# A change to a kernel

A Trainium2 kernel in raw Bass. Each change is traced through the code before it is run; then its result is given, and at the end why.

## The inputs

From the reference program:

~~~python
D_MODEL = 1024
BATCH = 1
SEQ = 1024
DEPTH = 2
DEC_BATCH = 1
DEC_SEQ = 64
PAST_LEN = 1024
CHUNK = 64
D_MIX = D_MODEL
A_WIDTH = D_MIX // 2
A_BLOCKS = 8
A_BLOCK_W = A_WIDTH // A_BLOCKS
CONV_W = 4
LRU_C = 8.0
B_HEAD_DIM = 64
B_WIDTH = D_MIX // 4
B_HEADS = B_WIDTH // B_HEAD_DIM
IDX_HEADS = 8
IDX_DIM = 32
TOPK_MAX = 256
C_HALF = 32
C_HEAD_DIM = 2 * C_HALF
C_WIDTH = D_MIX // 4
C_HEADS = C_WIDTH // C_HEAD_DIM
Q_BLOCK = 128
EPS = 1e-6
IN_SIZES = (A_WIDTH, A_WIDTH, B_WIDTH, B_WIDTH, B_WIDTH, B_WIDTH, IDX_HEADS * IDX_DIM, IDX_DIM, IDX_HEADS,
            C_WIDTH, C_WIDTH, C_WIDTH, C_WIDTH)
D_IN = sum(IN_SIZES)
kernel_name = 'hybrid_rglru_dsa_diffattn_stream_step'
~~~

The reference program's inputs, by name, type and shape:

~~~text
x_prompt: float32 [1, 1024, 1024]
x_sample: float32 [1, 64, 1024]
cache_a_conv: float32 [2, 1, 3, 512]
state_a_h: float32 [2, 1, 512]
cache_b_k: float32 [2, 1, 1024, 4, 64]
cache_b_v: float32 [2, 1, 1024, 4, 64]
cache_b_kidx: float32 [2, 1, 1024, 32]
cache_c_k: float32 [2, 1, 1024, 4, 64]
cache_c_v: float32 [2, 1, 1024, 4, 64]
norm_pre: float32 [2, 1024]
norm_post: float32 [2, 1024]
w_in: float32 [2, 1024, 3368]
w_out: float32 [2, 1024, 1024]
a_conv_w: float32 [2, 4, 512]
a_conv_b: float32 [2, 512]
a_rg_w: float32 [2, 8, 64, 64]
a_rg_b: float32 [2, 512]
a_in_w: float32 [2, 8, 64, 64]
a_in_b: float32 [2, 512]
a_lambda: float32 [2, 512]
c_lam_q1: float32 [2, 32]
c_lam_k1: float32 [2, 32]
c_lam_q2: float32 [2, 32]
c_lam_k2: float32 [2, 32]
c_subln: float32 [2, 64]
~~~

## The kernel

This version passes the check below. Parts that the changes do not touch are left out, as marked.

~~~python
import concourse.bass as bass
from concourse import mybir
from contextlib import ExitStack
DEPTH = 2
P = 128
DM = 1024
KT = DM // P
NPR, NSA = 1024, 64
N = NPR + NSA
NT = 9
SAMPLE = NT - 1
PAST = 1024
AW = 512
AJ = AW // P
TAPS = 4
AXW = (TAPS - 1) + NPR + (TAPS - 1) + NSA
ACW = AXW - (TAPS - 1)
AS0 = NPR + TAPS - 1
HB, DB = 4, 64
HC, DC = 4, 64
CHALF = 32
HI, DI = 8, 32
TOPK = 256
EPS = 1e-6
LRU_C = 8.0
BW = 256
UW = 256
BANK = 512
LOWEST = -3.4028234663852886e38
MASKED = -1e30
UNITS = ["iq", "ik", "ax0", "ax1", "cq", "bq", "ag0", "ag1", "ck", "bk", "bv", "bg", "cv", "cg"]
RING = 2
C_CONVW, C_CONVB, C_RB, C_IB, C_LAM, C_BUF, C_H0 = 0, 16, 20, 24, 28, 32, 44
C_GPRE, C_INIT, C_LAMV, C_SUB = 48, 56, 58, 58 + 4 * CHALF
C_N = C_SUB + DC
def rows(t):
    return P if t < SAMPLE else NSA
def width(t):
    return P * (t + 1) if t < SAMPLE else PAST + NSA
def pieces(w):
    return [(c, min(BANK, w - c)) for c in range(0, w, BANK)]
def even_pieces(w):
    n = -(-w // BANK)
    return [(w // n * i, BANK * i, w // n) for i in range(n)]
TOKENS = [(0, 384), (384, 384), (768, 320)]
FBANKS = 4
GATE = [(0, 364), (364, 364), (728, 363)]
TMG = [(0, 2), (2, 4), (4, 6), (6, 8), (8, 9)]
GATES_AT = [3, 5, 7, 9]
ROOT_AT = 14
SCORED = [t for t in range(NT) if width(t) > TOPK]
# ... lines 52 to 55 left out
SCW = _at
IXW = SCW // 2 + N
ORDER = [2, SAMPLE, 3, 0, 1, 4, 5, 6, 7]
BITS = 31
SPLITS = [6, 2, BITS - 8]
FIRST_PROJ = 3
BACKLOG = 4
YTR = 2
def units_of(t, kind):
    return 2 if (t, kind) == (SAMPLE, "B") else 4
ATT = [(t, kind, h) for t in ORDER for kind in "CB" for h in range(units_of(t, kind))]
NTH = [ORDER.index(t) for t, _, _ in ATT]
FIRST = [NTH.index(n) for n in range(NT)] + [len(ATT)]
FIRST_B = [FIRST[n] + 4 for n in range(NT)]
def maps_of(i):
    t, kind, _ = ATT[i]
    return 2 if kind == "C" and t != SAMPLE else 1
def last_map(n, kind):
    i = (FIRST_B[n] if kind == "C" else FIRST[n + 1]) - 1
    return ("qk", i, maps_of(i) - 1)
def schedule():
    units = ATT
    steps = []
    waiting = []
    finish = []
    def qk(i):
        return [("qk", i, m) for m in range(maps_of(i))]
    def some_proj():
        if not waiting:
            return []
        n, q = waiting.pop(0)
        return [("proj", n, q)] + ([("square", n)] if q == 3 else [])
    steps += qk(0)
    for i, (t, kind, h) in enumerate(units):
        nk = -(-width(t) // P)
        groups = [("tr", i, g) for g in range(-(-nk // 4))]
        nxt = qk(i + 1) if i + 1 < len(units) else []
        fill = []
        if i >= FIRST[ORDER.index(SAMPLE) + 1] + FIRST_PROJ and (kind == "C" or len(waiting) > BACKLOG):
            fill = some_proj()
        steps += nxt[:1]
        pv = [("pv", i - 1)] if i else []
        if len(groups) == 1:
            steps += pv
        if finish:
            steps.append(("rows", finish.pop(0)))
# ... lines 102 to 104 left out
        if len(groups) > 1:
            steps += pv
        steps += groups[1:]
        n = NTH[i]
        if i - FIRST[n] == YTR and n:
            steps.append(("ytr", n - 1))
            waiting += [(n - 1, q) for q in range(4)]
    steps.append(("pv", len(units) - 1))
    steps += [("rows", n) for n in finish]
    while waiting:
# ... lines 115 to 123 left out
    def mm(u, s, p):
        return [("mm", u, s, p, k) for k in range(KT)]
# ... lines 126 to 130 left out
    def after_piece(done):
        new = []
        if done in GATES_AT:
            j = GATES_AT.index(done)
            new += [("ga", j, g, p) for g in range(2) for p in range(3)]
        if done == ROOT_AT:
            new.append(("root",))
        return new
# ... lines 139 to 166 left out
KPIECES = [(u, s, p) for u in ("ck", "bk") for s in range(2) for p in range(len(TOKENS))]
STAGE = 384
STEPS = schedule()
FRONT = front()
STACKED = [n for n in range(NT) if ORDER[n] != SAMPLE]
PAD_C_AT = [FIRST_B[n] if ORDER[n] != SAMPLE else FIRST[n] + 1 for n in range(NT - 1)] + [None]
MAPS = [s for s in STEPS if s[0] == "qk"]
SLOT = {k: n for n, k in enumerate(MAPS)}
RINGJOB = {k: n for n, k in enumerate([("fm",) + s[1:4] if s[0] == "mm" else s for s in FRONT
                                       if s[0] in ("ga", "tm") or (s[0] == "mm" and s[4] == 0)])}
XJOB = {k: n for n, k in enumerate([s for s in FRONT if s[0] in ("xt", "iw", "iqs", "ix", "ixr")])}
UNIT_END = {u: ("fm", u, 1, 2) for u in UNITS[:10]} | {u: ("tm", u, len(TMG) - 1) for u in UNITS[10:]}
UNIT_END["ik"] = ("fm", "ik", 0, 2)
TJOB = {k: n for n, k in enumerate([s for s in STEPS if s[0] in ("tr", "ytr")])}
def groups_of(i):
    return -(-(-(-width(ATT[i][0]) // P)) // 4)
def build(nc, x0, w_in, acst, gate_w, npost, w_out, ckT, kidxT, vcache,
          y, o_k, o_ik, o_v, o_conv, o_h):
    f32, bf16, i32, u16 = mybir.dt.float32, mybir.dt.bfloat16, mybir.dt.int32, mybir.dt.uint16
    ALU = mybir.AluOpType
    ACT = mybir.ActivationFunctionType
    X = mybir.AxisListType.X
    ctx = ExitStack()
    with ctx:
        f32r = mybir.dt.float32r
        room = [nc.sbuf_base]
        def region(name, cols):
            at = (room[0] + 31) // 32 * 32
            room[0] = at + 4 * cols
            return nc.alloc_sbuf_tensor_at(name, [P, cols], f32, offset=at), at
        def rounded(name, cols, at):
            return nc.alloc_sbuf_tensor_at(name, [P, cols], f32r, offset=at)
        def sb(name, cols, dt=f32):
            at = (room[0] + 31) // 32 * 32
            room[0] = at + cols * (2 if dt == bf16 else 4)
            return nc.alloc_sbuf_tensor_at(name, [P, cols], dt, offset=at)
        r_xn, at_xn = region("r_xn", KT * N)
        r_qk, at_qk = region("r_qk", 8 * N)
        r_vg, at_vg = region("r_vg", NT * DM)
        r_ax, at_ax = region("r_ax", AJ * AXW)
        r_ag, at_ag = region("r_ag", AJ * N)
        r_ix, at_ix = region("r_ix", IXW)
        r_sc, at_sc = region("r_sc", SCW + 64)
        r_w, at_w = region("r_w", RING * KT * UW + 320)
        r_res, at_res = region("r_res", DM)
        r_q0, at_q0 = region("r_q0", DM)
        r_q1, at_q1 = region("r_q1", DM)
        cst = sb("cst", C_N)
        ident = sb("ident", P)
        diagm = sb("diagm", P, bf16)
        diag2 = sb("diag2", P, bf16)
        chunk = sb("chunk", P, bf16)
        mhalf = sb("mhalf", HC)
        selh = rounded("selh", P, (room[0] + 31) // 32 * 32)
        sell = rounded("sell", P, (room[0] + 31) // 32 * 32 + 4 * P)
        room[0] = (room[0] + 31) // 32 * 32 + 8 * P
        sm = sb("sm", 256)
        smi = sb("smi", 32, i32)
        xnT = r_xn[:, :].rearrange("p (k n) -> p k n", k=KT)
        kTc = r_xn[:, 0:4 * PAST].rearrange("p (c n) -> p c n", c=4)
        vc = r_xn[:, 4 * PAST:8 * PAST].rearrange("p (k n) -> p k n", k=8)
        wo = r_xn[:, 0:KT * DM].rearrange("p (k n) -> p k n", k=KT)
        qk = r_qk[:, :].rearrange("p (c n) -> p c n", c=8)
        QK0 = {"cq": 4, "bq": 6}
        vg = r_vg[:, :].rearrange("p (t n) -> p t n", t=NT)
        VG0 = {"bv": 0, "bg": 1, "cv": 2, "cg": 3}
        xt = [r_vg[:, t * DM:(t + 1) * DM] for t in range(NT)]
        xsq = r_qk[:, 4 * N:4 * N + DM]
        rl = [r_vg[:, b * N:(b + 1) * N] for b in range(2)]
        ac = [r_vg[:, j * ACW:(j + 1) * ACW] for j in range(AJ)]
        tw = [r_vg[:, (AJ + j) * ACW:(AJ + j + 1) * ACW] for j in range(AJ)]
        tall = r_vg[:, AJ * ACW:2 * AJ * ACW]
        ax = [r_ax[:, j * AXW:(j + 1) * AXW] for j in range(AJ)]
        yTb = [[vg[:, t, 256 + 512 * (c // 2) + P * (c % 2):256 + 512 * (c // 2) + P * (c % 2) + P]
                for t in range(NT)] for c in range(4)]
        yT4 = r_vg[:, :].rearrange("p (t a b c n) -> p t a b c n", t=NT, a=2, b=2, c=2)
        ag = r_ag[:, :].rearrange("p (j n) -> p j n", j=AJ)
        iks = rounded("iks", N, at_ix)
        ikcs = rounded("ikcs", PAST, at_ix + 4 * N)
        ikf = r_ix[:, N + PAST:2 * N + PAST]
        ikc = r_sc[:, SCW - PAST:SCW]
        iwT = r_sc[0:HI, SCW - PAST - N:SCW - PAST]
        iqs = [rounded("iqs%d" % b, HI * P, at_vg + 4 * (2 * N + b * HI * P)) for b in range(2)]
        iqp = [rounded("iq_" + b, 2 * N, at_qk + 4 * n * 2 * N) for n, b in enumerate(("hi", "lo"))]
        iq3 = [a[:, :].rearrange("p (c n) -> p c n", c=2) for a in iqp]
        iqs4 = [a[:, :].rearrange("p (g c n) -> p g c n", g=4, c=2) for a in iqs]
        kst = {"C": rounded("kst_c", 4 * N, at_qk)[:, :].rearrange("p (h n) -> p h n", h=4),
               "B": rounded("kst_b", 4 * N, at_ax)[:, :].rearrange("p (h n) -> p h n", h=4)}
        qc = [rounded("qc_" + b, 8 * P, at)[:, :].rearrange("p (g m c n) -> p g m c n", g=2, m=2, c=2)
              for b, at in (("hi", at_q0), ("lo", at_q1))]
        qb = [rounded("qb_" + b, 4 * P, at)[:, :].rearrange("p (g c n) -> p g c n", g=2, c=2)
              for b, at in (("hi", at_xn + 4 * KT * DM), ("lo", at_w + 4 * 3904))]
        kraw_st = [r_q1[:, b * STAGE:(b + 1) * STAGE] for b in range(2)]
        klo_st = [rounded("klo%d" % b, STAGE, at_q0 + 4 * b * STAGE) for b in range(2)]
        gpost = r_ix[:, SCW // 2:SCW // 2 + DM]
        xres = r_sc[:, 4 * N:4 * N + DM]
        qsc = r_res[:, 0:8 * NSA].rearrange("p (h c m n) -> p h c m n", h=2, c=2, m=2)
        qsb = r_res[:, 8 * NSA:12 * NSA].rearrange("p (c h n) -> p c h n", c=2, h=2)
        ksn = r_res[:, 12 * NSA:16 * NSA].rearrange("p (c n) -> p c n", c=4)
        ixh = r_ix[:, :].bitcast(bf16)
        unsel = {t: ixh[:, SC0[t]:SC0[t] + width(t)] for t in SCORED}
        eqs = ixh[:, SCW:SCW + N]
        eqn = r_ix[:, :].bitcast(u16)[:, SCW + N:SCW + 2 * N]
        sc = {t: r_sc[:, SC0[t]:SC0[t] + width(t)] for t in SCORED}
        ex = [r_sc[:, b * N:(b + 1) * N] for b in range(4)]
        ring = [r_w[:, b * KT * UW:(b + 1) * KT * UW].rearrange("p (k n) -> p k n", k=KT) for b in range(RING)]
        pT = [r_w[:, b * NT * P:(b + 1) * NT * P].rearrange("p (k n) -> p k n", k=NT) for b in range(2)]
        yt = [r_w[:, 2 * NT * P + b * 512:2 * NT * P + (b + 1) * 512] for b in range(2)]
        ysq = r_w[:, 2 * NT * P + 1024:2 * NT * P + 1024 + DC]
        mixsq = r_w[:, :].bitcast(bf16)[:, 2 * (2 * NT * P + 1024 + DC):2 * (2 * NT * P + 1024 + DC) + DM]
        mixsq2 = mixsq.rearrange("p (s b) -> p s b", s=2)
        wg = r_res[:, :].rearrange("p (j g n) -> p j g n", j=AJ, g=2)
        res = r_res
        res2, gpost2 = (a[:, :].rearrange("p (s b) -> p s b", s=2) for a in (r_res, gpost))
        ssx, rsx = sm[:, 0:NT], sm[:, 16:16 + NT]
        iw = sm[:, 32:32 + NT * HI].rearrange("p (t h) -> p t h", t=NT)
        cnt, need = sm[:, 104:111], sm[:, 112:119]
        sp4, nsp8 = sm[:, 124:128], sm[:, 220:224]
        spt = sm[:, 128:144].rearrange("p (a j) -> p a j", a=4)
        lams = sm[:, 144:148]
        nlam = sm[:, 148:149]
        negm = sm[:, 152:156]
        den = sm[:, 156:160]
        rden = sm[:, 160:164]
        mixc = sm[:, 164:166]
        msc, rsc = sm[:, 168:172], sm[:, 172:176]
        sso, rso = sm[:, 176:178], sm[:, 178:180]
        hl = sm[:, 184:192].rearrange("p (j g) -> p j g", j=AJ)
        cvl = sm[:, 192:216].rearrange("p (j g c) -> p j g c", j=AJ, g=2)
        lamp = sm[:, 216:217]
        v, smask, cb, kb = smi[:, 0:7], smi[:, 7:14], smi[:, 14:21], smi[:, 21:28]
        bits = sb("bits", 32, i32)
        lamjunk = r_q1[:, 0:CHALF]
        sub2 = sb("sub2", DC)
        ps = ctx.enter_context(nc.psum_tensor("ps", [P, 8 * BANK], f32))
        slot_ap = [ps[:, 0:3 * BANK], ps[:, 3 * BANK:6 * BANK]]
        tbank = ps[:, 6 * BANK:7 * BANK]
        obank = ps[:, 7 * BANK:7 * BANK + 2 * DC]
        mixb = ps[:, 2 * BANK:4 * BANK].rearrange("p (s b) -> p s b", s=2)
        SEMS = []
        def sem(name):
            s = ctx.enter_context(nc.semaphore(name))
            SEMS.append(s)
            return s
        ring_filled = [sem("ring_filled%d" % b) for b in range(FBANKS)]
        ring_drained = [sem("ring_drained%d" % b) for b in range(FBANKS)]
        x_filled = [sem("x_filled0"), sem("x_filled1")]
        x_drained = [sem("x_drained0"), sem("x_drained1")]
        filled = [sem("filled_a"), sem("filled_b")]
        drained = [sem("drained_a"), sem("drained_b")]
        t_filled, t_drained = sem("t_filled"), sem("t_drained")
        o_filled, o_drained = sem("o_filled"), sem("o_drained")
        mix_filled, mix_drained = sem("mix_filled"), sem("mix_drained")
        x_in = [sem("x_in%d" % t) for t in range(NT)]
        cst_in, wg_zero, wg_in = sem("cst_in"), sem("wg_zero"), sem("wg_in")
        w_ready = [sem("w_ready0"), sem("w_ready1")]
        ikc_in = sem("ikc_in")
        ss_ready, rs_ready, xs_ready = sem("ss_ready"), sem("rs_ready"), sem("xs_ready")
        rl_used = sem("rl_used")
        pads = sem("pads")
        conv_done, cvl_done = sem("conv_done"), sem("cvl_done")
        sp_e, sp_ready = sem("sp_e"), sem("sp_ready")
        dve_step, pool_step = sem("dve_step"), sem("pool_step")
        tanh_ready, ez_ready, ez1_ready = sem("tanh_ready"), sem("ez_ready"), sem("ez1_ready")
        ikf_ready, high_ready, kc_high, kc_low = sem("ikf_ready"), sem("high_ready"), sem("kc_high"), sem("kc_low")
        kn_low = sem("kn_low")
        qc_hi, qc_lo, qb_hi, qb_lo = sem("qc_hi"), sem("qc_lo"), sem("qb_hi"), sem("qb_lo")
        qc_in, qb_in = sem("qc_in"), sem("qb_in")
        qs_ready, qp_zero = sem("qs_ready"), sem("qp_zero")
        kraw_ready, klo_ready, ksn_ready = sem("kraw_ready"), sem("klo_ready"), sem("ksn_ready")
        k_stored = [sem("k_stored0"), sem("k_stored1")]
        klo_in = [sem("klo_in0"), sem("klo_in1")]
        decay_done, gx_done = sem("decay_done"), sem("gx_done")
        m2_ready, root_ready = sem("m2_ready"), sem("root_ready")
        u_ready, h_ready, ya_ready = sem("u_ready"), sem("h_ready"), sem("ya_ready")
        hl_ready = sem("hl_ready")
        sel_ready = sem("sel_ready")
        lam_s, lam_e, lam_ready = sem("lam_s"), sem("lam_e"), sem("lam_ready")
        negm_ready, comb_ready = sem("negm_ready"), sem("comb_ready")
        yh_ready, y_ready = sem("yh_ready"), sem("y_ready")
        yT_ready = sem("yT_ready")
        sso_ready, rso_ready, res_ready = sem("sso_ready"), sem("rso_ready"), sem("res_ready")
        xres_in = sem("xres_in")
        kc_in, wo_in, gpost_in = sem("kc_in"), sem("wo_in"), sem("gpost_in")
        stored, y_stored, ik_stored = sem("stored"), sem("y_stored"), sem("ik_stored")
        setup = ctx.enter_context(nc.semaphore("setup"))
        bits_made = ctx.enter_context(nc.semaphore("bits_made"))
        diag_made = ctx.enter_context(nc.semaphore("diag_made"))
        with nc.Block() as block:
            @block.vector
            def _(dve):
                for b in range(BITS):
                    ins = nc.vector.memset(sm[:, 224 + b:225 + b], float(2 ** (BITS - 1 - b)))
                ins.then_inc(bits_made, 1)
                dve.wait_ge(bits_made, 1)
                nc.vector.tensor_copy(bits[:, 0:BITS], sm[:, 224:224 + BITS]).then_inc(bits_made, 1)
                dve.wait_ge(setup, 4)
                idr = r_xn[:, 0:P]
                nc.vector.tensor_copy(idr, ident[:, :]).then_inc(setup, 1)
                dve.wait_ge(setup, 5)
                fold = r_xn[:, P:P + DI]
                nc.vector.tensor_tensor(fold, idr[:, 0:DI], idr[:, DI:2 * DI], ALU.add).then_inc(setup, 1)
                dve.wait_ge(setup, 6)
                nc.vector.tensor_tensor(fold, fold, idr[:, 2 * DI:3 * DI], ALU.add).then_inc(setup, 1)
                dve.wait_ge(setup, 7)
                nc.vector.tensor_tensor(fold, fold, idr[:, 3 * DI:4 * DI], ALU.add).then_inc(setup, 1)
                dve.wait_ge(setup, 8)
                for n, m in enumerate((selh, sell)):
                    nc.vector.memset(m[:, :].bitcast(f32), 0.0).then_inc(setup, 1)
                    dve.wait_ge(setup, 9 + 3 * n)
                    for g in (n, n + 2):
                        nc.vector.tensor_copy(m[:, DI * g:DI * (g + 1)], fold).then_inc(setup, 1)
            @block.gpsimd
            def _(pool):
                nc.gpsimd.memset(ident[:, :], 0.0).then_inc(setup, 1)
                nc.gpsimd.memset(diagm[:, :], 0.0).then_inc(setup, 1)
                nc.gpsimd.memset(mhalf[:, :], -0.5)
                nc.gpsimd.memset(chunk[:, :], 0.0).then_inc(setup, 1)
                pool.wait_ge(setup, 3)
                nc.gpsimd.memset(chunk[0:64, 64:128], 1.0)
                nc.gpsimd.affine_select(out=ident[:, :], in_=ident[:, :], compare_op=ALU.not_equal, fill=1.0,
                                        base=0, pattern=[[-1, P]], channel_multiplier=1).then_inc(setup, 1)
                nc.gpsimd.affine_select(out=diagm[:, :], in_=diagm[:, :], compare_op=ALU.not_equal, fill=MASKED,
                                        base=0, pattern=[[-1, P]], channel_multiplier=1).then_inc(diag_made, 1)
                nc.gpsimd.memset(diag2[:, :], 0.0).then_inc(diag_made, 1)
                pool.wait_ge(diag_made, 2)
                for h in range(2):
                    nc.gpsimd.tensor_copy(diag2[0:NSA, NSA * h:NSA * (h + 1)], diagm[0:NSA, 0:NSA])
        def on_slot(key, w=3 * BANK, r=P):
            slot = slot_ap[SLOT[key] % 2][0:r, :]
            if ATT[key[1]][0] != SAMPLE and SLOT[key] % 2:
                slot = slot[:, BANK:]
            return slot[:, 0:min(w, slot.shape[1])]
        def wait_filled(eng, key):
            n = SLOT[key]
            eng.wait_ge(filled[n % 2], n // 2 + 1)
        def wait_drained(eng, key):
            n = SLOT[key]
            eng.wait_ge(drained[n % 2], n // 2 + 1)
        def drains(ins, key):
            return ins.then_inc(drained[SLOT[key] % 2], 1)
        def on_ring(key, w=BANK, r=P):
            b = RINGJOB[key] % FBANKS
            return ps[0:r, BANK * b:BANK * b + w]
        def wait_ring_filled(eng, key):
            n = RINGJOB[key]
            eng.wait_ge(ring_filled[n % FBANKS], n // FBANKS + 1)
        def wait_ring_drained(eng, key):
            n = RINGJOB[key]
            eng.wait_ge(ring_drained[n % FBANKS], n // FBANKS + 1)
        def drains_ring(ins, key):
            return ins.then_inc(ring_drained[RINGJOB[key] % FBANKS], 1)
        def wait_unit(eng, u, s):
            for p in range(len(TOKENS)):
                wait_ring_drained(eng, ("fm", u, s, p))
        def on_x(key, w=2 * BANK, r=P):
            b = FBANKS + 2 * (XJOB[key] % 2)
            return ps[0:r, BANK * b:BANK * b + w]
        def wait_x_filled(eng, key):
            n = XJOB[key]
            eng.wait_ge(x_filled[n % 2], n // 2 + 1)
        def wait_x_drained(eng, key):
            n = XJOB[key]
            eng.wait_ge(x_drained[n % 2], n // 2 + 1)
        def drains_x(ins, key):
            return ins.then_inc(x_drained[XJOB[key] % 2], 1)
        def tokens_ready(eng):
            for key in list(RINGJOB)[-FBANKS:]:
                wait_ring_drained(eng, key)
        def sample_v(kt, kind, h):
            n = 2 * DB if kind == "B" else DB
            col = (0 if kind == "B" else BW) + n * h
            if kt < PAST // P:
                return vc[:, kt, col:col + n], P
            col = {"B": 0, "C": 2}[kind] * BW + n * h
            return vg[0:NSA, SAMPLE, col:col + n], NSA
        def evac_pT(eng, copy, i, g):
            r, w = P, width(ATT[i][0])
            eng.wait_ge(t_filled, TJOB[("tr", i, g)] + 1)
            if i >= 2 and g == 0:
                eng.wait_ge(o_filled, i - 1)
# ... lines 448 to 455 left out
        def combine(dve, link, i, f):
            t, kind, h = ATT[i]
            r, w = P, width(t)
            vec = nc.vector
# ... lines 460 to 477 left out
        def divide(dve, i, link):
            t, kind, h = ATT[i]
            n, r = NTH[i], rows(t)
            vec = nc.vector
# ... lines 482 to 504 left out
        for layer in range(DEPTH):
            x_from = y if layer else x0
            with nc.Block() as block:
                @block.sync
                def _(sp):
                    def load_x(t):
                        r0 = P * t
                        sp.dma_start(xt[t][0:rows(t), :], x_from[r0:r0 + rows(t), :]).then_inc(x_in[t], 16)
                    def load_unit(u):
                        if u >= RING:
                            wait_ring_filled(sp, UNIT_END[UNITS[u - RING]])
                        sp.dma_start(ring[u % RING], w_in[layer, u]).then_inc(w_ready[u % RING], 16)
# ... lines 517 to 548 left out
                    def cross_c(n):
                        r = rows(ORDER[n])
                        for half, ready in zip(qc, (qc_hi, qc_lo)):
                            sp.wait_ge(ready, 4 * STACKED.index(n) + 4)
                            for g in range(2):
                                for m in range(2):
                                    p0, p1 = DB * g + CHALF * m, DB * (1 - g) + CHALF * m
                                    sp.dma_start(half[p1:p1 + CHALF, g, m, :, 0:r].bitcast(f32),
                                                 half[p0:p0 + CHALF, g, m, :, 0:r].bitcast(f32))\
                                      .then_inc(qc_in, 16)
                    def cross_b(n):
                        r = rows(ORDER[n])
                        for half, ready in zip(qb, (qb_hi, qb_lo)):
                            sp.wait_ge(ready, 2 * STACKED.index(n) + 2)
                            for g in range(2):
                                sp.dma_start(half[DB * (1 - g):DB * (2 - g), g, :, 0:r].bitcast(f32),
                                             half[DB * g:DB * (g + 1), g, :, 0:r].bitcast(f32)).then_inc(qb_in, 16)
# ... lines 566 to 581 left out
                    for n, c in enumerate((0, 2)):
                        sp.dma_start(o_v[layer, n, 0:NPR].rearrange("(t p) n -> p t n", p=P),
                                     vg[:, 0:SAMPLE, c * BW:(c + 1) * BW]).then_inc(stored, 16)
                        sp.dma_start(o_v[layer, n, NPR:N], vg[0:NSA, SAMPLE, c * BW:(c + 1) * BW]).then_inc(stored, 16)
                    last = max(i for i, (t, _, _) in enumerate(ATT) if t == SAMPLE)
                    def finish(n):
                        t = ORDER[n]
                        r, r0 = rows(t), P * t
                        if n >= 1:
                            sp.wait_ge(res_ready, n)
                        sp.dma_start(xres[0:r, :], x_from[r0:r0 + r, :]).then_inc(xres_in, 16)
                    def store(n):
                        t = ORDER[n]
                        r, r0 = rows(t), P * t
                        sp.wait_ge(res_ready, n + 1)
                        sp.dma_start(y[r0:r0 + r, :], res[0:r, :]).then_inc(y_stored, 16)
# ... lines 598 to 600 left out
                    for s in STEPS:
                        if s[0] == "qk" and s[2] == 0:
                            n = NTH[s[1]]
                            if s[1] == PAD_C_AT[n] and n + 1 in STACKED:
                                cross_c(n + 1)
                            if s[1] == FIRST[n] and n in STACKED[1:]:
                                cross_b(n)
                        elif s == ("pv", last):
                            sp.wait_ge(o_filled, last + 1)
                            sp.dma_start(wo, w_out[layer]).then_inc(wo_in, 16)
# ... lines 611 to 618 left out
                def _(pool):
                    steps = [0]
                    def link(ins):
                        steps[0] += 1
                        ins.then_inc(pool_step, 1)
                        pool.wait_ge(pool_step, steps[0])
# ... lines 625 to 687 left out
                    def pad_c(n):
                        t, r = ORDER[n], rows(ORDER[n])
                        cols = slice(P * t, P * t + r)
                        if t == SAMPLE:
# ... lines 692 to 717 left out
                    def pad_b(n):
                        t, r = ORDER[n], rows(ORDER[n])
                        cols = slice(P * t, P * t + r)
                        if t == SAMPLE:
# ... lines 722 to 747 left out
                    for s in STEPS:
                        if s[0] == "qk" and s[2] == 0:
                            n = NTH[s[1]]
                            if s[1] == PAD_C_AT[n]:
                                pad_c(n + 1)
                            if s[1] == FIRST[n] and n:
                                pad_b(n)
                        if s[0] == "pv":
                            t, kind, h = ATT[s[1]]
                            if h < units_of(t, kind) - 1:
                                continue
# ... lines 759 to 775 left out
                        elif s[0] == "square":
                            n = s[1]
                            r = rows(ORDER[n])
                            b = n % 2
                            pool.wait_ge(sso_ready, n + 1)
# ... lines 781 to 784 left out
                        elif s[0] == "rows":
                            n = s[1]
                            r = rows(ORDER[n])
                            pool.wait_ge(mix_drained, n + 1)
                            pool.wait_ge(xres_in, 16 * (n + 1))
# ... lines 790 to 792 left out
                def _(act):
# ... lines 794 to 850 left out
                    def weights_out():
                        key = ("iw",)
                        wait_x_filled(act, key)
                        nc.scalar.activation(sm[:, 32:32 + SAMPLE * HI], on_x(key, SAMPLE * HI), ACT.Copy)
                        drains_x(nc.scalar.activation(sm[0:NSA, 32 + SAMPLE * HI:32 + NT * HI],
                                                      on_x(key, NT * HI)[0:NSA, SAMPLE * HI:NT * HI], ACT.Copy), key)
                    def stack_out(t, half):
                        key = ("iqs", t, half)
                        r = rows(t)
                        wait_x_filled(act, key)
                        if t in SCORED[2:] and half == 0:
                            wait_x_filled(act, ("ix", SCORED[SCORED.index(t) - 2], HI - 1))
                        src = on_x(key).rearrange("p (g n) -> p g n", g=2)[:, :, 0:2 * r]\
                            .rearrange("p g (c n) -> p g c n", c=2)
                        drains_x(nc.scalar.activation(iqs4[SCORED.index(t) % 2][:, 2 * half:2 * half + 2, :, 0:r], src,
                                                      ACT.Copy), key)
                    def relu_out(key, n):
# ... lines 868 to 878 left out
                        cn = pcs[0][2]
                        src = on_x(key, 2 * BANK, r).rearrange("p (b n) -> p b n", b=2)[:, 0:len(pcs), 0:cn]
                        dst = rl[n % 2][0:r, 0:w].rearrange("p (b n) -> p b n", b=len(pcs))
                        drains_x(nc.scalar.activation(dst, src, ACT.Relu, scale=scale), key)
# ... lines 883 to 903 left out
                    def rows_out(u, g):
                        key = ("tm", u, g)
                        t0, t1 = TMG[g]
                        wait_ring_filled(act, key)
                        if u == UNITS[10] and g == 0:
                            act.wait_ge(ya_ready, AJ)
                            act.wait_ge(hl_ready, 1)
                        r = rows(t0)
                        c = VG0[u] * BW
                        src = on_ring(key, (t1 - t0) * BW, r).rearrange("p (t n) -> p t n", n=BW)
                        fn = ACT.Silu if u[1] == "g" else ACT.Copy
                        drains_ring(nc.scalar.activation(vg[0:r, t0:t1, c:c + BW], src, fn), key)
# ... lines 916 to 935 left out
                    for s in STEPS:
                        if s[0] == "qk":
                            i, m = s[1], s[2]
                            r, w = P, width(ATT[i][0])
                            c = nmap % 4
                            act.wait_ge(negm_ready, nmap + 1)
                            if i >= 2:
                                last = TJOB[("tr", i - 2, groups_of(i - 2) - 1)]
                                act.wait_ge(t_filled, last + 1)
                            ins = nc.scalar.activation(ex[2 * (i % 2) + m][0:r, 0:w], on_slot(s, w, r), ACT.Exp,
                                                       bias=negm[0:r, c:c + 1], accum_out=den[0:r, c:c + 1])
                            drains(ins, s)
                            nmap += 1
                        elif s[0] == "tr" and ATT[s[1]][1] == "C":
                            i, g = s[1], s[2]
                            evac_pT(act, nc.scalar.copy, i, g)
                        elif s[0] == "ytr":
                            n = s[1]
                            t = ORDER[n]
                            r = rows(t)
                            act.wait_ge(t_filled, TJOB[s] + 1)
# ... lines 957 to 960 left out
                        elif s[0] == "square":
                            n = s[1]
                            r = rows(ORDER[n])
                            act.wait_ge(mix_filled, n + 1)
                            if n >= 1:
# ... lines 966 to 971 left out
                def _(dve):
                    steps = [0]
                    def link(ins):
                        steps[0] += 1
                        ins.then_inc(dve_step, 1)
                        dve.wait_ge(dve_step, steps[0])
# ... lines 978 to 987 left out
                    def scale_x(t):
                        r = rows(t)
                        dve.wait_ge(rs_ready, t + 1)
                        vec.tensor_scalar(xt[t][0:r, :], xt[t][0:r, :], rsx[0:r, t:t + 1], None,
                                          ALU.mult).then_inc(xs_ready, 1)
# ... lines 993 to 1090 left out
                    def count(bound, last_inc):
                        for c, t in enumerate(SCORED):
                            b = bound if isinstance(bound, float) else bound[0:rows(t), c:c + 1]
                            ins = vec.tensor_scalar(unsel[t][0:rows(t), :], sc[t][0:rows(t), :], b, None,
                                                    ALU.is_ge, ALU.add, accum_out=cnt[0:rows(t), c:c + 1])
                        return ins
# ... lines 1097 to 1103 left out
                    def search(first, rounds):
                        for b in range(first, first + rounds):
                            link(count(cb.bitcast(f32), None))
                            link(vec.tensor_scalar(kb, cnt, float(TOPK), float(2 ** (BITS - 1 - b)),
                                                   ALU.is_lt, ALU.mult))
                            if b + 1 < BITS:
                                link(vec.scalar_tensor_tensor(cb, kb, bits[:, b + 1:b + 2], cb,
                                                              ALU.bitwise_or, ALU.bitwise_xor))
                            else:
                                link(vec.tensor_tensor(cb, cb, kb, ALU.bitwise_xor))
# ... lines 1114 to 1155 left out
                    dve.wait_ge(lam_ready, 1)
                    first = {i: MAPS.index(("qk", i, 0)) for i in range(len(ATT))}
                    nmap = 0
                    for s in STEPS:
                        if s[0] == "qk":
                            i, m = s[1], s[2]
                            r, w = P, width(ATT[i][0])
                            c = nmap % 4
                            if m == 0 and i >= 1:
                                combine(dve, link, i - 1, first[i - 1])
                            wait_filled(dve, s)
                            if nmap >= 4:
                                wait_drained(dve, MAPS[nmap - 4])
                            vec.tensor_reduce(negm[0:r, c:c + 1], on_slot(s, w, r), X, ALU.max, negate=True)\
                               .then_inc(negm_ready, 1)
                            nmap += 1
                        elif s[0] == "tr":
                            i, g = s[1], s[2]
                            if g == 0 and i == len(ATT) - 1:
                                combine(dve, link, i, first[i])
                            if ATT[i][1] == "B":
                                evac_pT(dve, vec.tensor_copy, i, g)
                            if g == 0 and i >= 1:
                                divide(dve, i - 1, link)
                        elif s[0] == "pv" and s[1] == len(ATT) - 1:
                            divide(dve, s[1], link)
                        elif s[0] == "rows":
                            n = s[1]
                            r = rows(ORDER[n])
                            dve.wait_ge(rso_ready, n + 1)
                            if n == 0:
# ... lines 1187 to 1189 left out
                            vec.scalar_tensor_tensor(res2[0:r, :, :], mixb[0:r, :, :],
                                                            rso[0:r, n % 2:n % 2 + 1], gpost2[0:r, :, :],
                                                     ALU.mult, ALU.mult).then_inc(mix_drained, 1)
                @block.tensor
                def _(pe):
                    def wait_free(key):
                        n = SLOT[key]
                        if n >= 2:
                            pe.wait_ge(drained[n % 2], n // 2)
                    def fills(ins, key):
                        ins.then_inc(filled[SLOT[key] % 2], 1)
                    def wait_ring_free(key):
                        n = RINGJOB[key]
                        if n >= FBANKS:
                            pe.wait_ge(ring_drained[n % FBANKS], n // FBANKS)
                    def fills_ring(ins, key):
                        ins.then_inc(ring_filled[RINGJOB[key] % FBANKS], 1)
                    def wait_x_free(key):
                        n = XJOB[key]
                        if n >= 2:
                            pe.wait_ge(x_drained[n % 2], n // 2)
                    def fills_x(ins, key):
                        ins.then_inc(x_filled[XJOB[key] % 2], 1)
                    def transpose_x(t):
                        r = rows(t)
                        key = ("xt", t)
                        wait_x_free(key)
                        pe.wait_ge(xs_ready, t + 1)
                        for k in range(KT):
                            ins = nc.tensor.transpose(on_x(key)[:, P * k:P * k + r], xt[t][0:r, P * k:P * (k + 1)],
                                                      ident[0:r, 0:r])
                        fills_x(ins, key)
                    def unit_in(u):
                        n = UNITS.index(u)
                        pe.wait_ge(w_ready[n % RING], 16 * (n // RING + 1))
                        return ring[n % RING]
                    def channels(u, s, p, k):
                        key = ("fm", u, s, p)
                        w = ring[UNITS.index(u) % RING]
                        c0, cn = TOKENS[p]
                        if k == 0:
                            unit_in(u)
                            wait_ring_free(key)
                            if u == "iq":
                                t = min(3 * p + 2, SAMPLE)
                                wait_x_drained(pe, ("xt", t))
                                wait_x_drained(pe, ("xt", t - 1))
                        at = 0 if u != "ik" else DI
                        ins = nc.tensor.matmul(on_ring(key, cn), w[:, k, P * s + at:P * (s + 1) + at],
                                               xnT[:, k, c0:c0 + cn], start=(k == 0), stop=(k == KT - 1))
                        if k == KT - 1:
                            fills_ring(ins, key)
                    def head_weights():
                        key = ("iw",)
                        for p in range(len(TOKENS)):
                            wait_ring_drained(pe, ("fm", "ik", 0, p))
                        wait_x_free(key)
                        for t in range(NT):
                            ins = nc.tensor.transpose(on_x(key)[0:rows(t), HI * t:HI * (t + 1)],
                                                      iwT[:, P * t:P * t + rows(t)], ident[0:HI, 0:HI])
                        fills_x(ins, key)
                    def stack(t, half):
                        key = ("iqs", t, half)
                        r = rows(t)
                        wait_x_free(key)
                        for g in (2 * half, 2 * half + 1):
                            rg = slice(DI * g, DI * (g + 1))
                            b0 = BANK * (g % 2)
                            for n, m in enumerate((selh, sell)):
                                ins = nc.tensor.matmul(on_x(key)[:, b0:b0 + 2 * r], m[rg, :],
                                                       iq3[n][rg, :, P * t:P * t + r], start=(n == 0), stop=(n == 1))
                        fills_x(ins, key)
                    def index(t, h):
                        key = ("ix", t, h)
                        if h == 0:
                            wait_x_drained(pe, ("iqs", t, 0))
                            wait_x_drained(pe, ("iqs", t, 1))
                        wait_x_free(key)
                        q = iqs4[SCORED.index(t) % 2][:, h % 4, h // 4, :]
                        keys = iks if t < SAMPLE else ikcs
                        for c0, b0, cn in even_pieces(min(width(t), PAST)):
                            ins = nc.tensor.matmul(on_x(key)[:, b0:b0 + cn], q, keys[:, c0:c0 + cn], start=True, stop=True)
                        fills_x(ins, key)
                    def index_rest():
                        key = ("ixr",)
                        wait_x_free(key)
                        for h in range(HI):
                            q = iqs4[SCORED.index(SAMPLE) % 2][:, h % 4, h // 4, :]
                            ins = nc.tensor.matmul(on_x(key)[:, NSA * h:NSA * (h + 1)], q, iks[:, NPR:N],
                                                   start=True, stop=True)
                        fills_x(ins, key)
                    def gates(j, g, p):
                        key = ("ga", j, g, p)
                        c0, cn = GATE[p]
                        if (j, g, p) == (0, 0, 0):
                            pe.wait_ge(wg_in, 32)
                        if (g, p) == (0, 0):
                            pe.wait_ge(conv_done, j + 1)
                        wait_ring_free(key)
                        fills_ring(nc.tensor.matmul(on_ring(key, cn), wg[:, j, g, :], ac[j][:, c0:c0 + cn],
                                                    start=True, stop=True), key)
                    def token_rows(u, g):
                        key = ("tm", u, g)
                        t0, t1 = TMG[g]
                        w = unit_in(u)
                        wait_ring_free(key)
                        for t in range(t0, t1):
                            for k in range(KT):
                                ins = nc.tensor.matmul(on_ring(key)[0:rows(t), BW * (t - t0):BW * (t - t0 + 1)],
                                                       xnT[:, k, P * t:P * t + rows(t)], w[:, k, :],
                                                       start=(k == 0), stop=(k == KT - 1))
                        fills_ring(ins, key)
                    for s in FRONT:
                        if s[0] == "xt":
                            transpose_x(s[1])
                        elif s[0] == "mm":
                            channels(s[1], s[2], s[3], s[4])
                        elif s[0] == "iw":
                            head_weights()
                            pe.wait_ge(setup, 14)
                            for key in list(RINGJOB)[:2 * len(TOKENS)]:
                                wait_ring_drained(pe, key)
                            pe.wait_ge(kc_low, 1)
                            pe.wait_ge(kn_low, len(TOKENS))
                        elif s[0] == "iqs":
                            stack(s[1], s[2])
                        elif s[0] == "ix":
                            index(s[1], s[2])
                        elif s[0] == "ixr":
                            index_rest()
                        elif s[0] == "ga":
                            gates(s[1], s[2], s[3])
                        elif s[0] == "tm":
                            token_rows(s[1], s[2])
                    tokens_ready(pe)
                    for b in range(2):
                        pe.wait_ge(klo_in[b], 16 * len(KPIECES))
                    pe.wait_ge(ksn_ready, 4)
                    nqk = 0
                    seen_sample = False
                    for s in STEPS:
                        if s[0] == "qk":
                            i, m = s[1], s[2]
                            t, kind, h = ATT[i]
                            r, w = P, width(t)
                            if t == SAMPLE and not seen_sample:
                                pe.wait_ge(kc_in, 32)
                                seen_sample = True
                            wait_free(s)
                            n = NTH[i]
                            if h == 0 and m == 0:
                                if t == SAMPLE:
                                    pe.wait_ge(qs_ready, 1 if kind == "C" else 2)
                                elif kind == "C":
                                    pe.wait_ge(qc_in, 16 * 8 * (STACKED.index(n) + 1))
                                else:
                                    pe.wait_ge(qb_in, 16 * 4 * (STACKED.index(n) + 1))
                            g, c = h % 2, h // 2 if units_of(t, kind) == 4 else h
                            cc = (2 if kind == "C" else 0) + c
                            masked = unsel.get(t) if kind == "B" else None
                            if masked is not None:
                                pe.wait_ge(sel_ready, SCORED.index(t) + 1)
                            for c0, cn in pieces(w):
                                out = on_slot(s)[0:r, c0:c0 + cn]
                                diag = t < SAMPLE and c0 + cn == w and masked is None
                                more = diag or masked is not None
                                if t == SAMPLE:
                                    q = (qsc[:, g, c, :, :] if kind == "C" else qsb[:, c, :, :])\
                                        .rearrange("p a n -> p (a n)")
                                    keys = kTc[:, cc, c0:c0 + cn] if c0 < PAST else ksn[:, cc, :]
                                    ins = nc.tensor.matmul(out, q, keys, start=True, stop=not more)
                                else:
                                    for n2 in range(2):
                                        q = qc[n2][:, g, m, c, 0:r] if kind == "C" else qb[n2][:, g, c, 0:r]
                                        ins = nc.tensor.matmul(out, q, kst[kind][:, h, c0:c0 + cn], start=(n2 == 0),
                                                               stop=(n2 == 1 and not more))
                                if masked is not None:
                                    ins = nc.tensor.matmul(out, (diagm if t < SAMPLE else diag2)[:, :], masked[:, c0:c0 + cn],
                                                           start=False, stop=True)
                                elif diag:
                                    ins = nc.tensor.matmul(out[:, cn - P:cn], diagm[:, :], chunk[:, :],
                                                           start=False, stop=True)
                            fills(ins, s)
                        elif s[0] == "tr":
                            i, g = s[1], s[2]
                            r, w = P, width(ATT[i][0])
                            n = TJOB[s]
                            if n:
                                pe.wait_ge(t_drained, n)
                            if g == 0:
                                pe.wait_ge(comb_ready, i + 1)
                            for k in range(4 * g, min(4 * g + 4, -(-w // P))):
                                kn = min(P, w - P * k)
                                ins = nc.tensor.transpose(tbank[0:kn, P * (k - 4 * g):P * (k - 4 * g) + r],
                                                          ex[2 * (i % 2)][0:r, P * k:P * k + kn], ident[0:r, 0:r])
                            ins.then_inc(t_filled, 1)
                        elif s[0] == "pv":
                            i = s[1]
                            t, kind, h = ATT[i]
                            r, w = P, width(t)
                            pe.wait_ge(t_drained, TJOB[("tr", i, groups_of(i) - 1)] + 1)
                            if i:
                                pe.wait_ge(o_drained, i)
                            nk = -(-w // P)
                            for k in range(nk):
                                if t < SAMPLE:
                                    c = {"B": 0, "C": 2}[kind] * BW + DB * h
                                    vals, kn = vg[:, k, c:c + DB], P
                                else:
                                    vals, kn = sample_v(k, kind, h)
                                ins = nc.tensor.matmul(obank[0:r, 0:vals.shape[1]], pT[i % 2][0:kn, k, 0:r], vals,
                                                       start=(k == 0), stop=(k == nk - 1))
                            ins.then_inc(o_filled, 1)
                        elif s[0] == "ytr":
                            n = s[1]
                            t = ORDER[n]
                            r = rows(t)
                            pe.wait_ge(t_drained, TJOB[s])
                            pe.wait_ge(y_ready, 2 * n + 2)
                            for c in range(4):
                                ins = nc.tensor.transpose(tbank[:, P * c:P * c + r],
                                                          yt[n % 2][0:r, P * c:P * (c + 1)], ident[0:r, 0:r])
                            ins.then_inc(t_filled, 1)
                        elif s[0] == "proj":
                            n, part = s[1], s[2]
                            t = ORDER[n]
                            r = rows(t)
                            if part == 0:
                                if n:
                                    pe.wait_ge(mix_drained, n)
                                else:
                                    last = FIRST[ORDER.index(SAMPLE) + 1] - 1
                                    wait_drained(pe, ("qk", last, 0))
                                    wait_drained(pe, ("qk", last - 1, 0))
                                pe.wait_ge(t_drained, TJOB[("ytr", n)] + 1)
                            if n == 0 and part == 0:
                                pe.wait_ge(wo_in, 16)
                                pe.wait_ge(ya_ready, AJ)
                            c0, k0 = BANK * (part // 2), KT // 2 * (part % 2)
                            for k in range(k0, k0 + KT // 2):
                                yk = ag[:, k, P * t:P * t + r] if k < AJ else yTb[k - AJ][t][:, 0:r]
                                ins = nc.tensor.matmul(mixb[0:r, part // 2, :], yk, wo[:, k, c0:c0 + BANK],
                                                       start=(k == 0), stop=(k == KT - 1))
                            if part == 3:
# ... lines 1434 to 1437 left out
def kernel(x_prompt, x_sample, cache_a_conv, state_a_h, cache_b_k, cache_b_v, cache_b_kidx, cache_c_k, cache_c_v,
# ... lines 1439 to 1444 left out
    L = DEPTH
# ... lines 1446 to 1453 left out
    def cols(name):
        a, n = col[name]
        return w[..., a:a + n]
# ... lines 1457 to 1464 left out
    def channels(a, n):
        return np.asarray(a).reshape(L, n, AJ, P).transpose(0, 3, 1, 2)
# ... lines 1467 to 1478 left out
    def heads_first(a):
        return np.asarray(a).reshape(L, PAST, 2, P).transpose(0, 3, 2, 1)
# ... lines 1481 to 1496 left out
    args = [nc.dram_tensor(n, a.shape, mybir.dt.float32, kind="ExternalInput").ap() for n, a in arrays.items()]
    args += [nc.dram_tensor(n, s, mybir.dt.float32, kind="ExternalOutput").ap() for n, s in outs.items()]
# ... lines 1499 to 1507 left out
    def group(g):
        s = slice(0, NPR) if g == 0 else slice(NPR, N)
        return [c(o_conv[g]), c(o_h[g]), c(o_k[0][:, None, s]), c(o_v[0][:, None, s]), c(o_ik[:, None, s]),
                c(o_k[1][:, None, s]), c(o_v[1][:, None, s])]
    return tuple([c(y[None, 0:NPR]), c(y[None, NPR:N])] + group(0) + group(1))
~~~

## The check

Each version is built for the chip and then run in the instruction-level simulator with its race detector on. The run must end, and the outputs must be finite and agree with the reference within bounds. A version can fail by a data race, a semaphore race, a deadlock, NaN or inf, wrong values, a read of memory that it has not written, or a refusal by the build. The simulator fills memory that was never written with NaN and refuses most reads of bytes that still belong to an earlier tile. The race detector takes semaphore waits and drains, with what follows from them, as order. Queue order serves between TensorE's matmuls and transposes, except in the row-tile case below; on another engine it does not order a compute instruction's write after an earlier compute instruction's read, whatever the distance. It also counts as data races, when nothing orders them, two engines on one PSUM bank and 32-partition quadrant, reads included; two matmuls from different row tiles of one tiling mode into one bank and quadrant; and two Pool instructions in which different Q7 cores both read or both write the same 16 partitions, the cores being counted from each operand's start partition. A wait on an engine's compute instruction covers its earlier compute instructions. Most reads of SBUF or PSUM bytes last written under another tensor's name are refused, padding included.

## Change 1, to the kernel above

~~~diff
--- before.py
+++ after.py
@@ -302,6 +302,7 @@
         slot_ap = [ps[:, 0:3 * BANK], ps[:, 3 * BANK:6 * BANK]]
         tbank = ps[:, 6 * BANK:7 * BANK]
         obank = ps[:, 7 * BANK:7 * BANK + 2 * DC]
+        unread = ps[:, 7 * BANK + BANK // 2:7 * BANK + BANK // 2 + P]
         mixb = ps[:, 2 * BANK:4 * BANK].rearrange("p (s b) -> p s b", s=2)
         SEMS = []
         def sem(name):
@@ -1325,9 +1326,17 @@
                     for b in range(2):
                         pe.wait_ge(klo_in[b], 16 * len(KPIECES))
                     pe.wait_ge(ksn_ready, 4)
-                    nqk = 0
+                    def keep_busy(n):
+                        for _ in range(n):
+                            nc.tensor.matmul(unread, diagm[:, :], chunk[:, :], start=True, stop=True)
                     seen_sample = False
                     for s in STEPS:
+                        if s[0] == "tr" and s[1] == s[2] == 0:
+                            keep_busy(60)
+                        elif s[0] == "tr" and ATT[s[1]][0] == SAMPLE:
+                            keep_busy(8)
+                        elif s[0] == "pv" and ATT[s[1]][0] == ORDER[0]:
+                            keep_busy(6)
                         if s[0] == "qk":
                             i, m = s[1], s[2]
                             t, kind, h = ATT[i]
~~~

### Trace

1. The diff, hunk by hunk.
- Hunk 1 adds `unread`, a view of `ps`: columns 7·512+256 = 3840 to 3968, all 128 partitions, fp32, in PSUM bank 7.
- Hunk 2 removes `nqk = 0` and defines `keep_busy(n)`: n matmuls `diagm` × `chunk` into `unread`, `start=True, stop=True`, no semaphore.
- Hunk 2 calls it on TensorE before ("tr", 0, 0) (60 times), before each "tr" of a SAMPLE unit (8), and before each "pv" of tile `ORDER[0]` = 2 (6).

2. Operands. `diagm` and `chunk` are bf16 [128, 128] in SBUF; the output is 128 fp32 columns, bytes 1024 to 1536 of one bank. This is legal. Pool writes both operands in the setup block, under these names, before the layer loop. `nqk` is read in no printed TensorE line.

3. Who else uses bank 7 in the attention phase? `obank = ps[:, 7 * BANK:7 * BANK + 2 * DC]` is columns 3584 to 3712 of the same bank, disjoint from `unread`. The Trainium skill, page "PSUM — Partial Sum Buffer", states that two engines on one bank and quadrant collide even at disjoint columns, and the check counts it as a race. TensorE writes `obank` in "pv" and signals `o_filled`. "pv" i guards its write with `pe.wait_ge(o_drained, i)`, so another engine reads `obank` after each "pv". VectorE calls `divide(dve, i - 1, link)` at ("tr", i, 0). The body of `divide` is left out.

4. Written-bits. `start=True` clears the bits over all of bank 7, not the data. Each `keep_busy` sits between steps, never inside the k loop of "pv", whose first matmul has `start=(k == 0)`. The same page states that matmuls start and complete in program order, so no open sum is cut. Values in `obank` survive.

5. `keep_busy(60)` before ("tr", 0, 0). No "pv" has run in this layer. In the front phase, bank 7 belongs to x slot 1 (`b = FBANKS + 2 * (XJOB[key] % 2)` = 6, banks 6 and 7). Is its last reader covered? `tokens_ready(pe)` waits on the last four ring jobs. If these are the "tm" jobs drained by ScalarE in `rows_out`, and the x drains come earlier on ScalarE, the wait covers them. `front` and parts of the evacuation are left out, so this site stays unsettled.

6. `keep_busy(6)` before "pv" of tile 2. `width(2)` = 384, nk = 3, one group, so `schedule` gives per unit i: qk(i+1, 0), pv(i−1), then ("tr", i, 0) (lines 102 to 104 left out; "tr" groups must be emitted there, since only `groups[1:]` follows).
- pv(0): no earlier `obank` read in the layer; clean.
- pv(1), in trip i = 2. TensorE order: tr(1,0), qk(2,1), qk(3,0), `keep_busy(6)`, then the waits of pv(1). VectorE at tr(1,0) runs `divide(0)`, which reads pv(0)'s result in bank 7.

7. Does an earlier TensorE wait cover `divide(0)`? tr(1,0) waits `comb_ready >= 2` and `t_drained >= 1`; `combine(1)` runs at ("qk", 2, 0), before `divide(0)` on VectorE, so neither covers it. Map numbers: qk(i,m) has SLOT 2i+m for these C units. qk(3,0) is n = 6: `wait_free` needs `drained[0] >= 3`, the Exp of map 4 = qk(2,0). That Exp waits `negm_ready >= 5`, the reduce at qk(2,0), which precedes `divide(0)`. qk(2,1), n = 5, needs map 3, earlier still. No chain reaches `divide(0)`. `pe.wait_ge(o_drained, 1)` does, but it stands inside the "pv" branch, after `keep_busy(6)`. If qk(2,1) were placed before tr(1,0), the waits would be the same. The six writes into bank 7, all four quadrants, are unordered against the drain of pv(0).

8. The reverse direction: is the reader ordered after the filler matmuls? It needs only `o_filled >= 1`, raised by pv(0), which is issued before them. No order exists either way, whichever engine does the reading.

9. `keep_busy(8)` at SAMPLE. `width` = 1088, nk = 9, three groups; order tr(i,0), pv(i−1), tr(i,1), tr(i,2). The filler before tr(i,1) directly follows pv(i−1), with no wait, while `divide(i − 1)` reads that result. This is a second, later conflict on bank 7.

10. Semaphores. No increment or wait is added or moved, so counts and deadlock behaviour are unchanged.

11. Weighing. Operands, space and written-bits close. The filler writes share bank 7 with `obank` and precede the `o_drained` wait. The first conflict shown by printed lines is `keep_busy(6)` before pv(1) in layer 0 against the evacuation of pv(0); the SAMPLE sites repeat it many times. The forecast is a PSUM bank data race.

Verdict before the run: it fails with a data race (chance of passing: 4 in 100).

### Result

The version failed with a data race.

~~~text
PsumBankConflict: PSUM bank conflict (core 0): DVE READ(ps) and the earlier PE WRITE(ps) both use PSUM bank 7, partitions 0-31, and nothing orders them: the earlier instruction is PE instruction #1111 and engine DVE is only synchronized with PE instructions through #1099.
Prior Instruction I-5497 :  PE Matmult out=[dt.float32@ps_set+3840:[[4096, 128], [1, 128]]] in=[dt.bfloat16@chunk_64_set:[[128, 128], [1, 128]], dt.bfloat16@diagm_62_set:[[128, 128], [1, 128]]] start_tensor_calc=True stop_tensor_calc=True tile_size=(128, 128) tile_position=(0, 0) 
Current Instruction I-2998 : DVE TensorScalarPtr wait:S[o_filled]>=1 out=[dt.float32@r_w_56_set+2560:[[4416, 128], [1, 64]]] in=[dt.float32@ps_set+3584:[[4096, 128], [1, 64]], dt.float32@sm_68_set+160:[[256, 128], [1, 1]]] op0=AluOpType.mult reverse0=False op1=AluOpType.bypass reverse1=False apply_transpose=False is_tensor_scalar_addr=False is_scalar_tensor_tensor=False is_tensor_tensor_scan=False negate_second_output=False  update:S[o_drained]++1
  Fi
~~~

## Trying a fix

Steps 6 to 9 found it: PE #1111 is a filler write at column 3840, I-2998 is `divide(0)` reading 3584, synchronized through #1099. Pv fillers need the `o_drained` wait first; SAMPLE fillers have that slip too, and `tbank` after its existing `t_drained` wait adds none.

~~~diff
--- before.py
+++ after.py
@@ -1327,15 +1327,11 @@
                         pe.wait_ge(klo_in[b], 16 * len(KPIECES))
                     pe.wait_ge(ksn_ready, 4)
-                    def keep_busy(n):
+                    def keep_busy(n, out=unread):
                         for _ in range(n):
-                            nc.tensor.matmul(unread, diagm[:, :], chunk[:, :], start=True, stop=True)
+                            nc.tensor.matmul(out, diagm[:, :], chunk[:, :], start=True, stop=True)
                     seen_sample = False
                     for s in STEPS:
                         if s[0] == "tr" and s[1] == s[2] == 0:
                             keep_busy(60)
-                        elif s[0] == "tr" and ATT[s[1]][0] == SAMPLE:
-                            keep_busy(8)
-                        elif s[0] == "pv" and ATT[s[1]][0] == ORDER[0]:
-                            keep_busy(6)
                         if s[0] == "qk":
                             i, m = s[1], s[2]
@@ -1386,4 +1382,6 @@
                             if n:
                                 pe.wait_ge(t_drained, n)
+                            if ATT[i][0] == SAMPLE:
+                                keep_busy(8, tbank[:, 0:P])
                             if g == 0:
                                 pe.wait_ge(comb_ready, i + 1)
@@ -1400,4 +1398,6 @@
                             if i:
                                 pe.wait_ge(o_drained, i)
+                            if t == ORDER[0]:
+                                keep_busy(6)
                             nk = -(-w // P)
                             for k in range(nk):
~~~

Each bank 7 filler of a pv now follows the drain of the previous result and precedes the matmul that raises `o_filled`. Each SAMPLE filler follows `t_drained` and precedes the transposes that raise `t_filled` and overwrite what is read. No count changes. The 60 early fillers stay in bank 7; the run went past them without a message. The remaining risk is a left-out reader of bank 6 or 7, which seems small. Chance of passing: 90 in 100.

The patched version passed the check.

The run confirms that both moved groups of fillers pass together; neither hunk was run alone, and the patched version was not run on a chip. It cures the fault without a new wait. It gives up overlap: fillers no longer run during the `t_drained` wait, nor those of a pv during `o_drained`. For pv(0), "the drain of the previous result" is false: `if i:` skips it. "Overwrite what is read" rests on the left-out body of `evac_pT`: in the last SAMPLE group `kn` is 64, so the transpose leaves filler values in partitions 64 to 127 of `tbank`; the printed "pv" uses only the first 64 partitions of that block.

## Why change 1 failed

The rule that decides the case is in the Trainium skill, page "PSUM — Partial Sum Buffer": two engines on one bank and quadrant collide even at disjoint columns. Before the change, `pe.wait_ge(o_drained, i)` stood ahead of every write that a later "pv" made to bank 7. If a filler write and the read of `obank` overlap on a chip, the run ends with status 1004 and the reader mostly gets wrong data.

The trace in hindsight. Step 7 decided it: `pe.wait_ge(o_drained, 1)` stands after `keep_busy(6)`. Step 8, on the reverse direction, holds as well.

Steps 3 and 6 rested on left-out lines: the body of `divide` and the place of the first "tr" group. The message settles that VectorE is the reader of `obank`. By a count of the printed TensorE bodies, #1111 is the last of the six fillers, and the six instructions between #1099 and the fillers are tr(1,0) and qk(3,0) if #1099 ends qk(2,1), as the printed waits of VectorE suggest. The order tr(1,0), qk(2,1) in step 6 was then wrong; the other order, which step 7 allowed for, leaves its conclusion as it is. The doubt of step 5 did not come first, and the patched version passes with the 60 fillers left where they were. The second conflict, `keep_busy(8)` in step 9, was not reached by the failing run; the patched version moves those fillers to `tbank`.

To carry over. When filler matmuls are given a spare PSUM range, compute its bank and quadrants and list every other engine that touches them, since disjoint columns do not separate them. Check that each such access is ordered before or after the filler. Here that means issuing the filler after the wait that covers the earlier read and before the signal that starts the next one; a place just before the step that holds the wait gives no such order.
